# A change to a kernel

A Trainium2 kernel in raw Bass. Each change is traced through the code before it is run; then its result is given, and at the end why.

## The inputs

From the reference program:

~~~python
D_MODEL = 1024
BATCH = 1
SEQ = 128
DEPTH = 2
DEC_BATCH = 1
DEC_SEQ = 256
PAST_LEN = 128
GRID_W = 64
N_Q_HEADS = 8
N_KV_HEADS = 2
GQA_GROUP = N_Q_HEADS // N_KV_HEADS
HEAD_DIM = 64
AXIS_DIM = HEAD_DIM // 2
ATTN_WIDTH = N_Q_HEADS * HEAD_DIM
KV_WIDTH = N_KV_HEADS * HEAD_DIM
ROPE_THETA = 10000.0
Q_BLOCK = 128
HGRN_HEADS = 4
HGRN_K = 128
HGRN_V = 128
HGRN_WIDTH = HGRN_HEADS * HGRN_K
HGRN_CHUNK = 64
N_EXPERTS = 16
N_GROUPS = 4
EXPERTS_PER_GROUP = N_EXPERTS // N_GROUPS
TOP_K = 2
D_FF = 512
EPS = 1e-6
IN_WIDTHS = (ATTN_WIDTH, KV_WIDTH, KV_WIDTH, HGRN_WIDTH, HGRN_WIDTH, HGRN_WIDTH, HGRN_WIDTH, HGRN_WIDTH, D_MODEL, D_MODEL)
IN_COLS = ATTN_WIDTH + 2 * KV_WIDTH + 5 * HGRN_WIDTH + 2 * D_MODEL
kernel_name = 'hybrid_gqa_hgrn2_moe_diffusion_step'
F32 = jnp.float32
_drawn_inputs = setup_inputs
def setup_inputs(seed: int = 0) -> dict:
    key = jax.random.key(seed)
    ks = jax.random.split(key, 32)
    def nrm(k, shape, scale=1.0):
        return jax.random.normal(k, shape, F32) * scale
    return {
        'x_prompt': nrm(ks[0], (BATCH, SEQ, D_MODEL)),
        'x_sample': nrm(ks[1], (DEC_BATCH, DEC_SEQ, D_MODEL)),
        'cache_k': nrm(ks[2], (DEC_BATCH, DEPTH, N_KV_HEADS, PAST_LEN, HEAD_DIM)),
        'cache_v': nrm(ks[3], (DEC_BATCH, DEPTH, N_KV_HEADS, PAST_LEN, HEAD_DIM)),
        'state_fwd': nrm(ks[4], (DEC_BATCH, DEPTH, HGRN_HEADS, HGRN_K, HGRN_V), 0.5),
        'state_bwd': nrm(ks[5], (DEC_BATCH, DEPTH, HGRN_HEADS, HGRN_K, HGRN_V), 0.5),
        'c': nrm(ks[6], (DEC_BATCH, D_MODEL)),
        'c_ctx': nrm(ks[7], (D_MODEL,)),
        'norm1_w': 1.0 + nrm(ks[8], (DEPTH, D_MODEL), 0.02),
        'norm2_w': 1.0 + nrm(ks[9], (DEPTH, D_MODEL), 0.02),
        'w_mod': nrm(ks[10], (DEPTH, D_MODEL, 6 * D_MODEL), 0.5 * D_MODEL ** -0.5),
        'b_mod': nrm(ks[11], (DEPTH, 6 * D_MODEL), 0.02),
        'w_in': nrm(ks[12], (DEPTH, D_MODEL, IN_COLS), D_MODEL ** -0.5),
        'q_norm_w': 1.0 + nrm(ks[13], (DEPTH, HEAD_DIM), 0.02),
        'k_norm_w': 1.0 + nrm(ks[14], (DEPTH, HEAD_DIM), 0.02),
        'hgrn_lb_fwd': 1.0 + nrm(ks[15], (DEPTH, HGRN_WIDTH), 0.1),
        'hgrn_lb_bwd': 1.0 + nrm(ks[16], (DEPTH, HGRN_WIDTH), 0.1),
        'hgrn_norm_w': 1.0 + nrm(ks[17], (DEPTH, HGRN_V), 0.02),
        'w_br_attn': nrm(ks[18], (DEPTH, ATTN_WIDTH, D_MODEL), ATTN_WIDTH ** -0.5),
        'w_br_hgrn': nrm(ks[19], (DEPTH, HGRN_WIDTH, D_MODEL), HGRN_WIDTH ** -0.5),
        'w_out': nrm(ks[20], (DEPTH, D_MODEL, D_MODEL), D_MODEL ** -0.5),
        'w_router': nrm(ks[21], (D_MODEL, N_EXPERTS), D_MODEL ** -0.5),
        'b_router': nrm(ks[22], (N_EXPERTS,), 0.01),
        'w_exp_gate': nrm(ks[23], (DEPTH, N_EXPERTS, D_MODEL, D_FF), D_MODEL ** -0.5),
        'w_exp_up': nrm(ks[24], (DEPTH, N_EXPERTS, D_MODEL, D_FF), D_MODEL ** -0.5),
        'w_exp_down': nrm(ks[25], (DEPTH, N_EXPERTS, D_FF, D_MODEL), D_FF ** -0.5),
    }
def setup_inputs(seed=0):
    import zlib
    import numpy as np
    out = dict(_drawn_inputs(seed))
    spreads = {}
    factors = {'cache_k': 3.142,
     'state_fwd': 8.0,
     'state_bwd': 8.0,
     'norm1_w': 2.798,
     'q_norm_w': 8.0,
     'k_norm_w': 2.86,
     'hgrn_norm_w': 4.239}
    for name, (base, spread) in spreads.items():
        noise = np.random.default_rng([zlib.crc32(name.encode()), seed]).standard_normal(out[name].shape)
        drawn = base * np.exp(spread * noise) if base else spread * noise
        out[name] = __import__('jax').numpy.asarray(drawn.astype(out[name].dtype))
    for name, factor in factors.items():
        out[name] = (out[name] * factor).astype(out[name].dtype)
    return out
~~~

## The kernel

This version passes the check below. Parts that the changes do not touch are left out, as marked.

~~~python
from contextlib import ExitStack
import numpy as np
import concourse.bass as bass
from concourse import mybir
F32 = mybir.dt.float32
I32 = mybir.dt.int32
U8 = mybir.dt.uint8
ALU = mybir.AluOpType
ACT = mybir.ActivationFunctionType
AX = mybir.AxisListType
P = 128
D = 1024
KC = D // P
NT = 3
TOK = NT * P
DEPTH = 2
# ... lines 17 to 19 left out
NE, NG, EPG = 16, 4, 4
FF = 512
BLK = 64
# ... lines 23 to 25 left out
MAX_EXTRA = 12
YROWS = (NE + MAX_EXTRA) * BLK
XROWS = YROWS + BLK
FAR = 10000.0
NLOAD = NE - 2
XS = [len(range(s, NE, 3)) for s in (3, 4, 2)]
IDLE_TURN = 7
YS = [(NE + 1 - b) // 3 for b in range(3)]
MODS = 12
# ... lines 35 to 81 left out
def unit_slots(L):
# ... lines 83 to 85 left out
        held[s] = GROUP_NO[L, last_group(u)]
        slots.append(s)
# ... lines 88 to 94 stand in the diff
ATT_STEPS = 4 * NT
ATT_AT = {g: k for k, g in enumerate([("hq", 3)] + [("ff", h) for h in range(HH)] + [("fb", h) for h in range(HH)]
# ... lines 97 to 103 left out
Y0 = 16 * (MAX_EXTRA * BLK // P) // 3
V0 = 3
# ... lines 106 to 117 left out
    for cnd in range(2):
# ... lines 119 to 135 left out
def build(nc, a, o):
    y_prompt, y_sample, new_k, new_v, new_sf, new_sb = o
    mod_scr = nc.dram_tensor("mod_scr", [DEPTH, MODS, 2, 512], F32, kind="Internal").ap()
    part_scr = nc.dram_tensor("part_scr", [2, 4, 2, 512], F32, kind="Internal").ap()
    y_scr = nc.dram_tensor("y_scr", [YROWS, D], F32, kind="Internal").ap()
    x_scr = nc.dram_tensor("x_scr", [XROWS, D], F32, kind="Internal").ap()
    with ExitStack() as ctx:
        def sb(name, shape, dt=F32):
            return ctx.enter_context(nc.sbuf_tensor(name, shape, dt))
        def sem(name):
            return ctx.enter_context(nc.semaphore(name))
# ... lines 147 to 150 left out
        modb = sb("modb", [P, 3, 2, D])
# ... lines 152 to 154 left out
        gen = hT_gen[:, KC * TOK:KC * TOK + 9240]
# ... lines 156 to 176 left out
        half = sb("half", [P, 16])
# ... lines 178 to 184 left out
        S = ring[:, 4:6, :].rearrange("p a b -> p (a b)")
        Q = S[:, 0:1536].rearrange("p (t c) -> p t c", t=NT)
        sg = Q
# ... lines 188 to 196 left out
        MB = modb[:, 0:2].rearrange("p a b c -> p (a b c)")
# ... lines 198 to 204 left out
        Cflat = [gen[:, 4608:6156], gen[:, 6156:7704]]
        Cs = [c.rearrange("p (s t) -> p s t", s=SEG) for c in Cflat]
        v_rows = gen[:, 7704:9240].rearrange("p (t c) -> p t c", t=NT)
# ... lines 208 to 212 left out
        mergedS = gen[:, 4608:4608 + KC * TOK].rearrange("p (j t) -> p j t", j=KC)
        gs = gen[:, 2560:3328].rearrange("p (b t) -> p b t", b=2)
        wo_tmp = gen[:, 3328:4352].rearrange("p (b c) -> p b c", b=2)
        weights = [ring[:, s, :] for s in range(6)] + [MB, hT_gen[:, 0:4096], rows_nw[:, :]]
        off = [4096 - KC * TOK]
        def g(n):
            off[0] += n
# ... lines 220 to 242 stand in the diff
        pG = [ctx.enter_context(nc.psum_tensor(f"pG{i}", [P, 512], F32)) for i in range(2)]
        pS = ctx.enter_context(nc.psum_tensor("pS", [P, 2, 512], F32))
# ... lines 245 to 250 stand in the diff
        cst_ready = sem("cst_ready")
# ... lines 252 to 258 left out
        mod_stored = sem("mod_stored")
# ... lines 260 to 263 left out
        mc_evac = sem("mc_evac")
# ... lines 265 to 270 stand in the diff
        h_ready = sem("h_ready")
# ... lines 272 to 326 left out
        x_mid = sem("x_mid")
# ... lines 328 to 339 left out
        x_got = [sem(f"x_got{b}") for b in range(3)]
        xo_first = sem("xo_first")
# ... lines 342 to 344 left out
        e_gate = sem("e_gate")
        e_up = sem("e_up")
        e_silu = sem("e_silu")
        e_act = sem("e_act")
        e_aTp = sem("e_aTp")
        e_aT = sem("e_aT")
        e_down = sem("e_down")
        e_y = sem("e_y")
        e_ydma = [sem(f"e_ydma{b}") for b in range(3)]
        v_pe = sem("v_pe")
# ... lines 355 to 369 left out
        def loads_before(L, s):
            return sum(SLOT_LOADS[l][s] + EXPERT_LOADS[s] for l in range(L))
        def landed_n(L, name):
            n = UNIT_NO[L][name]
            s = UNIT_SLOT[L][n]
# ... lines 375 to 380 stand in the diff
            "mod": lambda L, i: (mod_evac, i + 1),
# ... lines 382 to 399 left out
        def bc(ap, shape, axis):
            return ap.unsqueeze(axis).broadcast_to(shape)
        @block.sync
        def _(sp):
# ... lines 404 to 410 left out
            ov = sp.alloc_register("sp_further")
            sp.reg_mov(ov, 0)
            def unit(L, name):
                s = UNIT_SLOT[L][UNIT_NO[L][name]]
                kind, i = name
                dst = ring[:, s, :].rearrange("p (k n) -> p k n", k=KC)
                if kind == "mod":
                    c0 = 512 * (i % MODS)
                    src = a["w_mod"][i // MODS].rearrange("(k p) n -> p k n", p=P)[:, :, c0:c0 + 512]
                elif kind == "wba" or kind == "wbh":
                    dst = ring[:, s, :].rearrange("p (k n) -> p k n", k=4)
                    src = a["w_br_attn" if kind == "wba" else "w_br_hgrn"][L].rearrange("(k p) n -> p k n", p=P)
                elif kind == "wo":
                    src = a["w_out"][L].rearrange("(k p) n -> p k n", p=P)[:, :, 512 * i:512 * (i + 1)]
                else:
                    width = 256 if kind == "kv" else 512
                    c0 = COL0[name]
# ... lines 428 to 441 stand in the diff
                count_further(e)
                sp.wait_ge(v_pe, sp.snap(ov) * 4 + (V0 - 2 if gate_and_up else V0))
            for L in range(DEPTH):
                for n, name in enumerate(MIX_UNITS[L]):
                    if n >= MIX_SLOTS:
                        sp.wait_ge(group, gno(L, last_group(MIX_UNITS[L][held_before(L, n)])) + 1)
                    elif L > 0:
                        if n == 0:
                            sp.wait_ge(e_down, L * NE - 2)
                            further_done(NE - 3)
                        if n == 1:
                            sp.wait_ge(e_down, L * NE)
                            count_further(NE - 2)
                            further_done(NE - 1)
                            sp.wait_ge(yg_in[NT - 1], 32 * L)
                    unit(L, name)
                    if (L, name) == (0, ("ff", 0)):
                        sp.wait_ge(zeroed, 1)
                        for i, r in enumerate(range(NE * BLK, YROWS, P)):
                            sp.dma_start(y_scr[r:r + P, :].rearrange("p (a c) -> p a c", a=4),
                                         bc(zeros, [P, 4, 256], 1)).then_inc((*e_ydma[0:2], v_dma)[i % 3], 16)
                        sp.dma_start(y_scr[(NE - 1) * BLK:NE * BLK, :].rearrange("p (a c) -> p a c", a=4),
                                     bc(zeros[0:BLK, :], [BLK, 4, 256], 1)).then_inc(x_zero, 16)
                        for r in range(0, XROWS - BLK, P):
                            sp.dma_start(x_scr[r:r + P, :].rearrange("p (a c) -> p a c", a=4),
                                         bc(zeros, [P, 4, 256], 1)).then_inc(x_zero, 16)
                        sp.dma_start(x_scr[XROWS - BLK:XROWS, :].rearrange("p (a c) -> p a c", a=4),
                                     bc(zeros[0:BLK, :], [BLK, 4, 256], 1)).then_inc(x_zero, 16)
                for slot in FIRST_EXPERTS[L]:
                    if slot < MIX_SLOTS:
                        last = max(n for n in range(NU[L]) if UNIT_SLOT[L][n] == slot)
                        sp.wait_ge(group, gno(L, last_group(MIX_UNITS[L][last])) + 1)
                    elif slot == MIX_SLOTS:
                        sp.wait_ge(o_T, NT * (L + 1))
                        if L == 0:
# ... lines 477 to 512 stand in the diff
                sp.wait_ge(x_done, NT * (DEPTH - 1) + t + 1)
# ... lines 514 to 518 left out
        def _(pool):
# ... lines 520 to 526 left out
            def load_mod(L, v, dst, s):
                for cnd in range(2):
                    src = bc(mod_scr[L, 2 * v:2 * v + 2, cnd, :], [P, 2, 512], 0)
                    pool.dma_start(modb[:, dst, cnd, :].rearrange("p (a n) -> p a n", a=2), src).then_inc(s, 16)
            def mean_root(s, n, stat0, width, done):
                pool.wait_ge(s, n)
                return pool.tensor_tensor(stat[:, stat0:stat0 + width], stat[:, stat0:stat0 + width],
                                          half[:, 0:width], ALU.pow).then_inc(done, 1)
# ... lines 535 to 537 left out
            for L in range(DEPTH):
                for t in range(NT):
                    mean_root(ms_done, 2 * NT * L + t + 1, t, 1, rstd_done)
                if L == 0:
                    pool.wait_ge(landed[3], 16)
                    for n, (dst, name, w) in enumerate(((qnw, "q_norm_w", HD), (knw, "k_norm_w", HD), (hnw, "hgrn_norm_w", HK))):
                        for l in range(DEPTH):
                            pool.dma_start(dst[:, l, :], a[name][l:l + 1, :].broadcast_to([P, w])).then_inc(small_in, 16)
# ... lines 546 to 607 left out
                for d, dst in ((0, E[0]), (1, W[0])):
                    pool.wait_ge(lv_mm, LEV_TILES * L + NT * (LEV_STEPS - 1 + d))
                    end = Cs[d][:, :, 128:129].broadcast_to([P, SEG, P])
                    pool.tensor_tensor(dst.rearrange("p (s t) -> p s t", s=SEG), end, Cs[d][:, :, 1 - d:129 - d],
                                       ALU.subtract).then_inc(fin_D, 1)
                for t in range(NT):
                    pool.wait_ge(sg_mul, NT * L + t + 1)
                    s4 = sg[:, t, :].rearrange("p (h v) -> p h v", h=HH)
                    pool.tensor_tensor(s4, s4, bc(hnw[:, L, :], [P, HH, HK], 1), ALU.mult).then_inc(sg_ready, 1)
                for t in range(NT):
                    mean_root(o_ms, NT * L + t + 1, 64 + 4 * t, HH, o_rstd)
                pool.wait_ge(mod_stored, 16 * (L + 1))
                load_mod(L, 2, 2, gate_in)
                pool.wait_ge(group, gno(L, ("wba", KC - 1)) + 1)
                pool.wait_ge(o_mm, NT * (L + 1))
                pool.wait_ge(st_ready, 4 * (L + 1))
                load_mod(L, 3, 0, mods_in)
# ... lines 625 to 632 stand in the diff
                    for c in range(2):
# ... lines 634 to 640 stand in the diff
                                                bass.IndirectOffsetOnAxis(ap=idx[:, c, t:t + 1], axis=0)
                                                ).then_inc(yg_in[t], 16)
        @block.scalar
        def _(act):
# ... lines 645 to 655 left out
            act.wait_ge(landed[0], 16)
# ... lines 657 to 668 left out
            def parts_store(m):
# ... lines 670 to 672 left out
                act.dma_start(part_scr[b].rearrange("q c n -> (q c) n"),
                              modb[0:P:16, 2, 0, 512 * b:512 * (b + 1)]).then_inc(part_out[b], 16)
# ... lines 675 to 680 left out
            def rows_store(L):
                act.wait_ge(mod_summed, L + 1)
                act.dma_start(mod_scr[L, MOD_FIRST:MODS].rearrange("u c (j i) -> (c j) u i", i=8),
                              mrow[:, :, :]).then_inc(mod_stored, 16)
# ... lines 685 to 715 left out
            def norm1_out(L, t):
                cnd = min(t, 1)
# ... lines 718 to 724 left out
            def norm2(L):
                for t in range(NT):
                    act.wait_ge(x_mid, 2 * NT * L + 2 * t + 2)
# ... lines 728 to 755 left out
            for L in range(DEPTH):
# ... lines 757 to 810 left out
                for t in range(NT):
                    ps = sync_group(L, ("g", t))
                    act.activation(sg[:, t, :], ps, ACT.Sigmoid).then_inc(sig_done, 1)
# ... lines 814 to 836 left out
                for d in range(2):
                    dst = (new_sf, new_sb)[d][0, L].rearrange("h k v -> k h v")
                    act.dma_start(dst, St_out[:, d, :, :]).then_inc(st_stored, 16)
# ... lines 840 to 854 left out
                act.activation(sc, bank[3][:, 0:NT * NE], ACT.Sigmoid).then_inc(rt_sc, 1)
                for hf in range(2):
                    act.wait_ge(e_gather, 2 * L + hf + 1)
                    act.copy(xT01[:, :, 4 * hf:4 * hf + 4, :],
# ... lines 859 to 870 stand in the diff
                    act.wait_ge(e_y, n + 2)
                    for hf in range(2):
                        act.dma_start(y_scr[bass.ds(p * (3 * BLK) + c * BLK, BLK), 512 * hf:512 * (hf + 1)],
                                      ysb[b][BLK * hf:BLK * (hf + 1), :]).then_inc(e_ydma[b], 16)
                    if load:
                        act.wait_ge(e_xTp, p * 3 + (NLOAD * L + c))
                        for hf in range(2):
# ... lines 878 to 884 stand in the diff
                        with act.Fori(0, more):
                            b = act.snap(further)
                            act.wait_ge(v_gate, b + 1)
                            act.activation(gsil, bank[6][:, 0:256], ACT.Silu).then_inc(v_act, 1)
                            row = act.snap(further_l, min_val=0, max_val=MAX_EXTRA - 1) * BLK + NE * BLK
                            for hf in range(2):
                                act.dma_start(xrow_o[BLK * hf:BLK * (hf + 1), :],
                                              x_scr[bass.ds(row + BLK, BLK), 512 * hf:512 * (hf + 1)]).then_inc(xo_got, 16)
                            act.wait_ge(v_dve, b * 4 + 5)
                            for hf in range(2):
                                act.dma_start(y_scr[bass.ds(row, BLK), 512 * hf:512 * (hf + 1)],
# ... lines 896 to 909 stand in the diff
                act.wait_ge(e_act, n + 1)
# ... lines 911 to 913 left out
                act.wait_ge(v_dma, act.snap(further) * 32 + Y0)
                act.wait_ge(xo_got, act.snap(further) * 32 + 1)
                act.sem_inc(y_all, 1)
                act.wait_ge(e_down, n + 1)
                act.copy(ysb[0], bank[1]).then_inc(e_y, 1)
# ... lines 919 to 921 left out
        def _(dve):
# ... lines 923 to 970 left out
            def mod_cols(m):
                l, v, k0 = m // MODS, m % MODS // 2, 4 * (m % 2)
                ps = sync_group(0, ("mc", m))[:, 0:8].rearrange("p (k c) -> p k c", c=2)
                dst = modT[:, l, v, k0:k0 + 4, :]
# ... lines 975 to 980 left out
            def mod_rows(L):
                for b in range(2):
                    dve.wait_ge(part_in[b], 16 * rows_before(MOD_LEV * (L + 2), b))
                dve.wait_ge(mod_stored, 16 * L)
# ... lines 985 to 993 left out
            def norm1_out(L, t):
                cnd = min(t, 1)
                dve.wait_ge(hT_made, 2 * NT * 2 * L + 2 * t + 1)
                for k in range(4):
                    ins = dve.tensor_scalar(hT[:, k, t * P:(t + 1) * P],
                                            bank[2 + 2 * t][:, P * k:P * (k + 1)],
                                            modT[:, L, 1, k, cnd:cnd + 1], modT[:, L, 0, k, cnd:cnd + 1],
# ... lines 1001 to 1007 left out
            def gated(t):
                y0 = results[:, t, 0, :]
                link(dve.tensor_tensor(y0, y0, modb[:, 2, min(t, 1), :], ALU.mult))
            def into_x(t, y):
                return dve.tensor_tensor(xs[:, t, :], xs[:, t, :], y, ALU.add)
            def last_added(L, t, hf):
                y0 = results[:, t, 0, 512 * hf:512 * (hf + 1)]
# ... lines 1015 to 1021 stand in the diff
                                            modb[:, 2, 0, 512 * hf:512 * (hf + 1)], ALU.mult)
                link(ins)
                link(into_x(0, last_y))
                pair(L, 0)
                gated(0)
                into_x(0, results[:, 0, 0, :]).then_inc(x_done, 1)
                pair(L, 1)
            def norm2(L, t):
# ... lines 1030 to 1034 left out
                x, scale, shift = (v.rearrange("p (c k) -> p c k", k=KC)
                                   for v in (xs[:, t, :], modb[:, 1, min(t, 1), :], modb[:, 0, min(t, 1), :]))
# ... lines 1037 to 1091 left out
            def fin(L, i, dst, src):
                dve.wait_ge(fin_E, 4 * L + i + 1)
                dve.tensor_tensor(dst, dst, src, ALU.mult).then_inc(fin_W, 1)
# ... lines 1095 to 1100 left out
            for L in range(DEPTH):
# ... lines 1102 to 1115 left out
                else:
                    combine_first(L - 1)
                    norm1_mean(L, 0)
# ... lines 1119 to 1127 stand in the diff
                        last_added(L - 1, 2, hf)
                    norm1_mean(L, 1)
                    gated(2)
# ... lines 1131 to 1181 left out
                for t in range(NT):
                    ps = sync_group(L, ("g", t))
                    dve.wait_ge(sig_done, (HH + NT) * L + HH + t + 1)
                    dve.tensor_tensor(sg[:, t, :], ps, sg[:, t, :], ALU.mult).then_inc(sg_mul, 1)
# ... lines 1186 to 1222 left out
                for t in range(NT):
# ... lines 1224 to 1226 left out
                    link(dve.tensor_tensor(o4, bank[O_BANK[t]].rearrange("p (h v) -> p h v", h=HH),
                                           bc(stat[:, 64 + 4 * t:68 + 4 * t], [P, HH, HK], 2), ALU.mult))
                    dve.tensor_tensor(orow[:, t, :], orow[:, t, :], sg[:, t, :], ALU.mult).then_inc(o_ready, 1)
                wba(L, 6)
                wba(L, 7)
                for j in range(KC):
                    ps = sync_group(L, ("wbh", j))
                    dve.wait_ge(gh_ready, KC * L + j + 1)
                    dve.tensor_tensor(gs[:, j % 2, :], ps[:, 0:TOK], gs[:, j % 2, :], ALU.mult).then_inc(wbh_done, 1)
# ... lines 1236 to 1242 stand in the diff
                    dve.tensor_tensor(wo_tmp[:, n % 2, :], ps, modb[:, 2, min(t, 1), 512 * i:512 * (i + 1)],
                                      ALU.mult).then_inc(wo_evac, 1)
                    dve.wait_ge(wo_evac, 2 * NT * L + n + 1)
                    x = xs[:, t, 512 * i:512 * (i + 1)]
                    dve.tensor_tensor(x, x, wo_tmp[:, n % 2, :], ALU.add).then_inc(x_mid, 1)
# ... lines 1248 to 1252 left out
                def xT_view(dst):
                    return dst.rearrange("p (a c) s -> p c a s", a=2)
# ... lines 1255 to 1295 left out
                dve.tensor_tensor(selm, oh0, oh1, ALU.add).then_inc(rt_sel, 1)
# ... lines 1297 to 1329 left out
                def activated(n):
                    dve.wait_ge(e_up, n + 1)
# ... lines 1332 to 1335 left out
                    dve.tensor_copy(aT_dst(aT), aT_src(5)).then_inc(e_aT, 1)
                def expert_of(p, c, turned=True):
                    activated(p * 3 + (L * NE + c))
                    if turned:
                        dve.wait_ge(e_xTp, p * 3 + (NLOAD * L + c))
                        dve.tensor_copy(xT_view(xT[(c + 1) % 3]), xT_src(4)).then_inc(e_xT, 1)
                    further_blocks(p * 3 + c, xT[c % 3])
                def further_blocks(e, x):
                    more = dve.value_load(nov[0:1, bass.ds(e, 1)], min_val=0, max_val=5)
                    with dve.If(more > 0):
                        with dve.Fori(0, more):
                            b = dve.snap(further)
                            dve.wait_ge(v_pe, b * 4 + 4)
                            dve.tensor_copy(xT_view(x), xT_src(7)).then_inc(v_dve, 1)
                            dve.wait_ge(v_pe, b * 4 + 5)
                            dve.wait_ge(v_act, b + 1)
                            dve.tensor_tensor(by_pairs(actb), pairs(bank[7][:, 0:256]), pairs(gsil),
                                              ALU.mult).then_inc(v_dve, 1)
                            dve.wait_ge(v_pe, b * 4 + 6)
                            dve.tensor_copy(aT_dst(aT_o), aT_src(6)).then_inc(v_dve, 1)
                            dve.wait_ge(v_pe, b * 4 + 7)
                            dve.wait_ge(v_dma, b * 32 + Y0)
                            dve.tensor_copy(y_o, bank[7]).then_inc(v_dve, 1)
                            dve.reg_add(further, further, 1)
                e = NE - 1
                link(dve.tensor_tensor(wlast.unsqueeze(2), t3(sc)[:, :, e:e + 1], t3(selm)[:, :, e:e + 1], ALU.mult))
                link(dve.tensor_tensor(wlast, wlast, wrec, ALU.mult))
                dve.wait_ge(e_gather, 2 * (L + 1))
                link(dve.tensor_tensor(Pm[:, :, :, :], iota.unsqueeze(1).unsqueeze(1).broadcast_to([P, NT, 2, BLK]),
                                       posm[:, :, e:e + 1].unsqueeze(3).broadcast_to([P, NT, 2, BLK]), ALU.is_equal))
                P3 = Pm.rearrange("p t e s -> p t (e s)")
                dve.tensor_tensor(P3, P3, bc(wlast, [P, NT, 2 * BLK], 2), ALU.mult).then_inc(last_onehot, 1)
# ... lines 1368 to 1378 stand in the diff
            for t in range(1, NT):
                if t > 1:
                    pair(DEPTH - 1, t)
                for hf in range(2):
                    last_added(DEPTH - 1, t, hf)
                gated(t)
                into_x(t, results[:, t, 0, :]).then_inc(x_done, 1)
        @block.tensor
        def _(pe):
            def transpose(out, in_, n=P):
                return pe.transpose(out, in_, ident[0:n, 0:n])
            def unit_in(L, name):
                s, n = landed_n(L, name)
                pe.wait_ge(landed[s], n)
# ... lines 1393 to 1516 left out
            def block64(dst_gate, dst_up, x, wg, wu):
                last = []
                for dst, w in ((dst_gate, wg), (dst_up, wu)):
                    if w is None:
# ... lines 1521 to 1527 stand in the diff
            def gather01(dst, hf):
                for k in range(4):
                    for t in range(NT):
# ... lines 1531 to 1538 stand in the diff
                return ins
            def turn(dst, src, n, c0=0):
                for c in range(c0, n):
                    ins = transpose(dst[:, P * c:P * (c + 1)], src[:, P * c:P * (c + 1)])
# ... lines 1543 to 1545 left out
            pe.sem_inc(v_pe, V0)
# ... lines 1547 to 1550 left out
            for L in range(DEPTH):
# ... lines 1552 to 1687 left out
                for t in range(NT + 1):
                    before = list(range(min(t, NT)))
                    for i, tt in enumerate(before):
                        ins = pe.matmul(bank[4][:, NE * t:NE * (t + 1)], ones, selm[:, NE * tt:NE * (tt + 1)],
                                        start=(i == 0), stop=(t == NT and i == NT - 1))
                    if t < NT:
                        ins = pe.matmul(bank[4][:, NE * t:NE * (t + 1)], tri, selm[:, NE * t:NE * (t + 1)],
# ... lines 1695 to 1700 left out
                for hf in range(2):
                    gather01(bank[4 * hf], hf).then_inc(e_gather, 1)
                pe.wait_ge(e_xT01, 2 * (L + 1))
# ... lines 1704 to 1741 stand in the diff
                            pe.wait_ge(xo_got, done * 32 + 1)
                            pe.wait_ge(v_dve, done * 4 + 1)
                            turn(bank[7], xrow_o, 4).then_inc(v_pe, 1)
                            pe.wait_ge(v_dve, done * 4 + 2)
                            block64(bank[6], None, x, wg, None).then_inc(v_gate, 1)
                            block64(None, bank[7], x, None, wu).then_inc(v_pe, 1)
                            pe.wait_ge(v_dve, done * 4 + 3)
                            turn(bank[6], actb, 2).then_inc(v_pe, 1)
                            pe.wait_ge(v_dve, done * 4 + 4)
                            down64(bank[7], aT_o, wd).then_inc(v_pe, 1)
# ... lines 1752 to 1772 stand in the diff
                        for u in range(2):
                            ins = pe.matmul(bank[2 + 2 * t + u], lastP[64 * u:64 * u + 64, t, :],
                                            ysb[0][64 * u:64 * u + 64, :], start=True, stop=True)
                        ins.then_inc(last_out, 1)
                expert_of(0, 0, False)
                pe.wait_ge(last_onehot, L + 1)
# ... lines 1779 to 1789 stand in the diff
        "w_br_hgrn", "w_out", "w_router", "b_router", "w_exp_gate", "w_exp_up", "w_exp_down"]
# ... lines 1791 to 1811 left out
~~~

## The check

Each version is built for the chip and then run in the instruction-level simulator with its race detector on. The run must end, and the outputs must be finite and agree with the reference within bounds. A version can fail by a data race, a semaphore race, a deadlock, NaN or inf, wrong values, a read of memory that it has not written, or a refusal by the build. The simulator fills memory that was never written with NaN and refuses most reads of bytes that still belong to an earlier tile.

## Change 1, to the kernel above

~~~diff
--- before.py
+++ after.py
@@ -88,7 +88,7 @@
     return slots, held
 UNIT_SLOT = [unit_slots(L)[0] for L in range(DEPTH)]
 SLOT_LOADS = [[UNIT_SLOT[L].count(s) for s in range(9)] for L in range(DEPTH)]
-EXPERT_LOADS = [6] * 3 + [5] * 6
+EXPERT_LOADS = [6] * 2 + [5] * 7
 FIRST_EXPERTS = [[4, 5] + sorted(range(MIX_SLOTS), key=lambda s: unit_slots(L)[1][s]) for L in range(DEPTH)]
 def held_before(L, n):
     return max(i for i in range(n) if UNIT_SLOT[L][i] == UNIT_SLOT[L][n])
@@ -220,23 +220,25 @@
             assert off[0] <= 9240
             return gen[:, off[0] - n:off[0]]
         Pm = g(NT * 2 * BLK).rearrange("p (t e s) -> p t e s", t=NT, e=2)
-        lastP = g(NT * P).rearrange("p (t n) -> p t n", t=NT)
-        xrow = [g(512) for _ in range(3)]
+        lastP = Pm.rearrange("p t e s -> p t (e s)")
+        xrow = [g(512), gen[:, 7192:7704], g(512)]
         xT01 = g(2 * KC * BLK).rearrange("p (e k s) -> p e k s", e=2, k=KC)
         xT = [xT01[:, 0], xT01[:, 1], g(KC * BLK).rearrange("p (k s) -> p k s", k=KC)]
         gsil, actb = g(256), g(256)
         aT = g(256).rearrange("p (k s) -> p k s", k=4)
-        ysb = [g(512) for _ in range(3)]
+        ysb = [g(512), g(512), gen[:, 7704:8216]]
         xrow_o = g(512)
-        aT_o = g(256).rearrange("p (k s) -> p k s", k=4)
+        aT_o = aT
         y_o = g(512)
         posm = g(NT * NE).rearrange("p (t e) -> p t e", t=NT)
         rlog = y_o[:, 0:TOK]
-        sc, sel, rank, top, oh0, oh1, selm, pos, t48, idxa = [g(NT * NE) for _ in range(10)]
+        sc, sel, rank, top, oh0, oh1, selm, pos, t48, idxa = [ysb[0][:, NT * NE * i:NT * NE * (i + 1)] for i in range(10)]
         cmp1, cmp2 = gsil[:, 0:192], actb[:, 0:192]
         gsum, grank, gb = g(12), g(12), g(12)
         cnt, novf, ovs, ob = g(16), g(16), g(16), g(16)
         idxf, wsum, wrec, wlast = g(6), g(NT), g(NT), g(NT)
+        assert off[0] <= 7192
+        spare = (modb[:, 2].rearrange("p a b -> p (a b)"), gen[:, 7192:9240])
         results = S[:, 0:2 * NT * D].rearrange("p (t c d) -> p t c d", t=NT, c=2)
         last_y = xT01.rearrange("p e k s -> p (e k s)")
         zeros = S[:, 7936:8192]
@@ -245,6 +247,8 @@
         pX = [ctx.enter_context(nc.psum_tensor(f"pX{i}", [P, 512], F32)) for i in range(4)]
         bank = [pG[0][:, :], pG[1][:, :], pS[:, 0, :], pS[:, 1, :]] + [x[:, :] for x in pX]
         landed = [sem(f"landed{s}") for s in range(9)]
+        spare_in = sem("spare_in")
+        down_half = sem("down_half")
         setup_in = sem("setup_in")
         prow_silu = sem("prow_silu")
         prow_T = sem("prow_T")
@@ -265,6 +269,7 @@
         y_scaled = sem("y_scaled")
         mods_in = sem("mods_in")
         gate_in = sem("gate_in")
+        gate2_in = sem("gate2_in")
         sq_done = sem("sq_done")
         ms_done = sem("ms_done")
         rstd_done = sem("rstd_done")
@@ -375,6 +380,21 @@
             return s, 16 * (loads_before(L, s) + UNIT_SLOT[L][:n].count(s) + 1)
         def landed_e(L, s, p):
             return 16 * (loads_before(L, s) + SLOT_LOADS[L][s]) + (p + 1) * 16
+        def slots_of(e):
+            if e < 2:
+                return 3 * e, 3 * e + 1, 3 * e + 2
+            return (9, 6, 7) if e == 2 else tuple((3 * (e % 3) + i - 1) % 9 for i in range(3))
+        def nth_load(e, i):
+            return e // 3 - 1 if e > 2 and slots_of(e)[i] == 8 else e // 3
+        def rows_of(w, k):
+            return w[:, :].rearrange("p (k n) -> p k n", k=k)
+        def gate_and_up(e):
+            sg, su, _ = slots_of(e)
+            wg = [rows_of(weights[sg], KC)[:, k, :] for k in range(KC)] if sg < 9 else \
+                [rows_of(x, 4)[:, k, :] for x in spare for k in range(4)]
+            return wg, [rows_of(weights[su], KC)[:, k, :] for k in range(KC)]
+        def down_of(e):
+            return rows_of(weights[slots_of(e)[2]], 4)
         def gno(L, name):
             return GROUP_NO[L, name]
         EVAC = {
@@ -428,14 +448,18 @@
                     dst = dst[:, :, 0:width]
                     src = a["w_in"][L].rearrange("(k p) n -> p k n", p=P)[:, :, c0:c0 + width]
                 sp.dma_start(dst, src).then_inc(landed[s], 16)
-            def expert(L, e, s0, part):
+            def expert(L, e, s, part):
                 if part < 2:
                     src = a[("w_exp_gate", "w_exp_up")[part]][L, e, :, :].rearrange("(p k) n -> p (k n)", p=P)
-                    dst = weights[s0 + part]
+                    dst = weights[s]
                 else:
                     src = a["w_exp_down"][L, e, :, :].rearrange("(a p c) n -> p a (c n)", a=2, p=P)
-                    dst = weights[s0 + part].rearrange("p (a m) -> p a m", a=2)
-                return sp.dma_start(dst, src).then_inc(landed[s0 + part], 16)
+                    dst = weights[s].rearrange("p (a m) -> p a m", a=2)
+                return sp.dma_start(dst, src).then_inc(landed[s], 16)
+            def token_rows(row, dst, s):
+                for hf in range(2):
+                    sp.dma_start(dst[BLK * hf:BLK * (hf + 1), :],
+                                 x_scr[row * BLK:(row + 1) * BLK, 512 * hf:512 * (hf + 1)]).then_inc(s, 16)
             def count_further(e):
                 sp.reg_add(ov, ov, sp.value_load(nov[0:1, bass.ds(e, 1)], min_val=0, max_val=5))
             def further_done(e, gate_and_up=False):
@@ -477,36 +501,63 @@
                             for s in (*e_ydma[0:2], v_dma):
                                 sp.wait_ge(s, Y0)
                             sp.wait_ge(x_zero, X0)
-                    expert(L, slot // 3, 3 * (slot // 3), slot % 3)
+                    expert(L, slot // 3, slot, slot % 3)
+                sp.wait_ge(x_mid, 2 * NT * (L + 1))
+                for hf in range(2):
+                    sp.dma_start(spare[hf], a["w_exp_gate"][L, 2, :, :].rearrange("(p h k) n -> p h (k n)", p=P, h=2)[:, hf, :]
+                                 ).then_inc(spare_in, 16)
                 sp.wait_ge(h_ready, NT * (2 * L + 2))
-                expert(L, 2, 6, 0)
+                expert(L, 2, 6, 1)
                 sp.wait_ge(rt_log, L + 1)
-                expert(L, 2, 6, 1)
+                expert(L, 2, 7, 2)
                 sp.wait_ge(route_ready, L + 1)
                 sp.wait_ge(e_gather, 2 * (L + 1))
                 sp.wait_ge(x_put, 16 * 2 * NT * (L + 1))
                 if L > 0:
                     sp.wait_ge(y_all, L)
                     sp.wait_ge(e_xTp, NLOAD * L)
-                for row, dst, s in ((NE, xrow_o, xo_first), *((e, xrow[e % 3], x_got[e % 3]) for e in (2, 3, 4))):
-                    for hf in range(2):
-                        sp.dma_start(dst[BLK * hf:BLK * (hf + 1), :],
-                                     x_scr[row * BLK:(row + 1) * BLK, 512 * hf:512 * (hf + 1)]).then_inc(s, 16)
-                expert(L, 2, 6, 2)
-                def behind(p, c):
-                    n, e, s0 = p * 3 + c, p * 3 + (c + 3), 3 * (c % 3)
-                    sp.wait_ge(e_gate, p * 3 + (L * NE + c + 1))
-                    further_done(n, gate_and_up=True)
-                    expert(L, e, s0, 0)
-                    sp.wait_ge(e_up, p * 3 + (L * NE + c + 1))
-                    expert(L, e, s0, 1)
-                    sp.wait_ge(e_down, p * 3 + (L * NE + c + 1))
+                token_rows(NE, xrow_o, xo_first)
+                token_rows(2, xrow[2], x_got[2])
+                expert(L, 3, 8, 0)
+                token_rows(3, xrow[0], x_got[0])
+                def behind(p, c, ahead=0):
+                    n = L * NE + c + 1
+                    follow = [(c + (3 * 3 + i + ahead) // 3, (i + ahead) % 3) for i in range(3)]
+                    sp.wait_ge(e_gate, p * 3 + n)
+                    further_done(p * 3 + c, gate_and_up=True)
+                    if c == 2:
+                        token_rows(4, xrow[1], x_got[1])
+                    else:
+                        e, part = follow[0]
+                        expert(L, p * 3 + e, slots_of(e)[part], part)
+                    e, part = follow[1]
+                    sp.wait_ge(e_up, p * 3 + n)
+                    expert(L, p * 3 + e, slots_of(e)[part], part)
+                    e, part = follow[2]
+                    sp.wait_ge(e_down, p * 3 + n)
                     sp.wait_ge(v_pe, sp.snap(ov) * 4 + V0)
-                    expert(L, e, s0, 2)
-                behind(0, 0)
-                with sp.Fori(0, 4) as p:
-                    for c in range(1, 4):
+                    expert(L, p * 3 + e, slots_of(e)[part], part)
+                for c in range(3):
+                    behind(0, c, 1 if c < 2 else 0)
+                with sp.Fori(0, 3) as p:
+                    for c in range(3, 6):
                         behind(p, c)
+                sp.wait_ge(e_gate, L * NE + NE - 3)
+                further_done(NE - 4, gate_and_up=True)
+                expert(L, NE - 1, slots_of(NE - 1)[0], 0)
+                sp.wait_ge(e_up, L * NE + NE - 3)
+                expert(L, NE - 1, slots_of(NE - 1)[1], 1)
+                sp.wait_ge(e_down, L * NE + NE - 3)
+                sp.wait_ge(v_pe, sp.snap(ov) * 4 + V0)
+                s = slots_of(NE - 1)[2]
+                src = a["w_exp_down"][L, NE - 1, :, :].rearrange("(a p c) n -> p a (c n)", a=2, p=P)
+                for hf in range(2):
+                    sp.dma_start(weights[s][:, 2048 * hf:2048 * (hf + 1)], src[:, hf, :]
+                                 ).then_inc((down_half, landed[s])[hf], 16)
+                sp.wait_ge(mod_stored, 16 * (L + 1))
+                for cnd in range(2):
+                    sp.dma_start(modb[:, 2, cnd, :].rearrange("p (a n) -> p a n", a=2),
+                                 bc(mod_scr[L, 10:12, cnd, :], [P, 2, 512], 0)).then_inc(gate2_in, 16)
             sp.wait_ge(x_done, NT * (DEPTH - 1) + 1)
             sp.dma_start(y_prompt[0], xs[:, 0, :]).then_inc(out_done, 16)
             for t in range(1, NT):
@@ -625,8 +676,6 @@
                 load_mod(L, 4, 1, mods_in)
                 for t in range(NT):
                     mean_root(ms_done, NT * (2 * L + 1) + t + 1, t, 1, rstd_done)
-                pool.wait_ge(x_mid, 2 * NT * (L + 1))
-                load_mod(L, 5, 2, gate_in)
                 pool.wait_ge(x_zero, X0)
                 pool.wait_ge(route_ready, L + 1)
                 for t in range(NT):
@@ -634,7 +683,7 @@
                         pool.indirect_dma_start(x_scr[:, :], bass.IndirectOffsetOnAxis(ap=idx[:, c, t:t + 1], axis=0),
                                                 hrow[:, t, :], None).then_inc(x_put, 16)
                 pool.wait_ge(y_all, L + 1)
-                pool.wait_ge(landed[1], landed_e(L, 1, NE // 3))
+                pool.wait_ge(landed[0], landed_e(L, 0, NE // 3))
                 for t in range(NT):
                     for c in range(2):
                         pool.indirect_dma_start(results[:, t, c, :], None, y_scr[:, :],
@@ -859,12 +908,14 @@
                              bank[4 * hf].rearrange("p (k e s) -> p e k s", k=4, e=2)).then_inc(e_xT01, 1)
                 act.wait_ge(route_ready, L + 1)
                 act.reg_mov(further_l, 0)
-                def expert_of(p, c, load=True):
+                def expert_of(p, c, load=True, first=False):
                     n = p * 3 + (L * NE + c)
                     b = c % 3
                     act.wait_ge(e_gate, n + 1)
                     act.wait_ge(e_act, n + 1)
                     act.activation(gsil, bank[2][:, 0:256], ACT.Silu).then_inc(e_silu, 1)
+                    if first and c == 2:
+                        further_blocks(c)
                     act.wait_ge(e_down, n + 1)
                     act.wait_ge(e_ydma[b], p * 32 + ((c // 3 + L * YS[b]) * 32 + YB[b]))
                     act.copy(ysb[b], bank[1]).then_inc(e_y, 1)
@@ -878,7 +929,8 @@
                             act.dma_start(xrow[(b + 1) % 3][BLK * hf:BLK * (hf + 1), :],
                                           x_scr[bass.ds(p * (3 * BLK) + (c + 4) * BLK, BLK),
                                                 512 * hf:512 * (hf + 1)]).then_inc(x_got[(b + 1) % 3], 16)
-                    further_blocks(p * 3 + c)
+                    if not (first and c == 2):
+                        further_blocks(p * 3 + c)
                 def further_blocks(e):
                     more = act.value_load(nov[0:1, bass.ds(e, 1)], min_val=0, max_val=5)
                     with act.If(more > 0):
@@ -896,14 +948,13 @@
                                               y_o[BLK * hf:BLK * (hf + 1), :]).then_inc(v_dma, 16)
                             act.reg_add(further, further, 1)
                             act.reg_add(further_l, further_l, 1)
-                expert_of(0, 0, False)
+                for c in range(3):
+                    expert_of(0, c, c > 0, True)
                 with act.Fori(0, 3) as p:
-                    for c in range(1, 4):
+                    for c in range(3, 6):
                         expert_of(p, c)
-                for c in range(1, 4):
-                    expert_of(3, c, c < 3)
-                for c in range(1, 3):
-                    expert_of(4, c, False)
+                for c in range(3, 6):
+                    expert_of(3, c, False)
                 further_blocks(NE - 1)
                 n = L * NE + NE - 1
                 act.wait_ge(e_gate, n + 1)
@@ -1015,7 +1066,7 @@
                 dve.wait_ge(last_out, NT * L + t + 1)
                 link(dve.tensor_tensor(y0, bank[2 + 2 * t + hf], y0, ALU.add))
             def combine_first(L):
-                dve.wait_ge(gate_in, 16 * 4 * (L + 1))
+                dve.wait_ge(gate2_in, 16 * 2 * (L + 1))
                 dve.wait_ge(last_out, NT * L + 1)
                 for hf in range(2):
                     ins = dve.tensor_tensor(last_y[:, 512 * hf:512 * (hf + 1)], bank[2 + hf],
@@ -1119,9 +1170,9 @@
                     last_added(L - 1, 1, 0)
                     norm1_rows(L, 0)
                     last_added(L - 1, 1, 1)
-                    gated(1)
                     dve.wait_ge(mc_evac, MOD_FIRST * (L + 1))
                     norm1_out(L, 0)
+                    gated(1)
                     into_x(1, results[:, 1, 0, :]).then_inc(x_done, 1)
                     pair(L - 1, 2)
                     for hf in range(2):
@@ -1236,7 +1287,7 @@
                     dve.wait_ge(wbh_done, KC * L + j + 1)
                     dve.tensor_tensor(mergedS[:, j, :], mergedT[:, j, :], gs[:, j % 2, :], ALU.add).then_inc(merged, 1)
                 norm_scale(L)
-                dve.wait_ge(gate_in, 16 * (4 * L + 2))
+                dve.wait_ge(gate_in, 16 * (2 * L + 2))
                 for n in range(2 * NT):
                     i, t = n % 2, n // 2
                     ps = sync_group(L, ("wo", n))
@@ -1368,11 +1419,11 @@
                 expert_of(0, 0, False)
                 dve.wait_ge(last_turned, L + 1)
                 dve.tensor_copy(lastP, bank[0][:, 0:NT * P].rearrange("p (t n) -> p t n", t=NT)).then_inc(last_weights, 1)
+                for c in range(1, 3):
+                    expert_of(0, c)
                 with dve.Fori(0, 4) as p:
-                    for c in range(1, 4):
+                    for c in range(3, 6):
                         expert_of(p, c)
-                for c in range(1, 3):
-                    expert_of(4, c)
                 further_blocks(NE - 1, xT[1])
                 activated(L * NE + NE - 1)
             combine_first(DEPTH - 1)
@@ -1521,7 +1572,7 @@
                         continue
                     for k in range(KC):
                         for hf in range(2):
-                            ins = pe.matmul(dst[64 * hf:64 * hf + 64, 0:256], x[:, k, :], w[:, k, 256 * hf:256 * (hf + 1)],
+                            ins = pe.matmul(dst[64 * hf:64 * hf + 64, 0:256], x[:, k, :], w[k][:, 256 * hf:256 * (hf + 1)],
                                             start=(k == 0), stop=(k == KC - 1))
                     last.append(ins)
                 return last[-1]
@@ -1531,8 +1582,10 @@
                         ins = pe.matmul(dst[:, P * k:P * (k + 1)], hrow[:, t, P * (4 * hf + k):P * (4 * hf + k + 1)],
                                         Pm[:, t, :, :].rearrange("p e s -> p (e s)"), start=(t == 0), stop=(t == NT - 1))
                 return ins
-            def down64(dst, x, w):
+            def down64(dst, x, w, half=None):
                 for k in range(4):
+                    if half is not None and k in half:
+                        pe.wait_ge(*half[k])
                     for hf in range(2):
                         ins = pe.matmul(dst[64 * hf:64 * hf + 64, :], x[:, k, :], w[:, k, 512 * hf:512 * (hf + 1)],
                                         start=(k == 0), stop=(k == 3))
@@ -1704,38 +1757,39 @@
                 def expert_of(p, c, turned=True):
                     n = p * 3 + (L * NE + c)
                     b = c % 3
-                    s0, nth = 3 * b, p + c // 3
-                    wg, wu = (weights[s0 + i].rearrange("p (k n) -> p k n", k=KC) for i in range(2))
-                    wd = weights[s0 + 2].rearrange("p (k n) -> p k n", k=4)
-                    pe.wait_ge(landed[s0], landed_e(L, s0, nth))
+                    sg, su, sd = slots_of(c)
+                    wg, wu = gate_and_up(c)
+                    if sg < 9:
+                        pe.wait_ge(landed[sg], p * 16 + landed_e(L, sg, nth_load(c, 0)))
+                    else:
+                        pe.wait_ge(spare_in, 32 * (L + 1))
                     pe.wait_ge(e_silu, n + 1)
                     block64(bank[2], None, xT[b], wg, None).then_inc(e_gate, 1)
-                    pe.wait_ge(landed[s0 + 1], landed_e(L, s0 + 1, nth))
+                    pe.wait_ge(landed[su], p * 16 + landed_e(L, su, nth_load(c, 1)))
                     pe.wait_ge(e_act, n + 1)
                     block64(None, bank[3], xT[b], None, wu).then_inc(e_up, 1)
                     if turned:
-                        pe.wait_ge(x_got[(b + 1) % 3], p * 32 + 32 * (XS[(b + 1) % 3] * L + 1))
+                        pe.wait_ge(x_got[(b + 1) % 3], p * 32 + 32 * (XS[(b + 1) % 3] * L + (c + 2) // 3))
                         turn(bank[4], xrow[(b + 1) % 3], 2)
                     pe.wait_ge(e_act, n + 2)
                     turn(bank[5], actb, 2).then_inc(e_aTp, 1)
                     if turned:
                         turn(bank[4], xrow[(b + 1) % 3], 4, 2).then_inc(e_xTp, 1)
                     pe.wait_ge(e_aT, n + 1)
-                    pe.wait_ge(landed[s0 + 2], landed_e(L, s0 + 2, nth))
+                    pe.wait_ge(landed[sd], p * 16 + landed_e(L, sd, nth_load(c, 2)))
                     pe.wait_ge(e_y, n + 1)
-                    down64(bank[1], aT, wd).then_inc(e_down, 1)
+                    down64(bank[1], aT, down_of(c)).then_inc(e_down, 1)
                     pe.wait_ge(route_ready, L + 1)
                     further_blocks(p * 3 + c, c, xT[b])
                     if turned:
                         pe.wait_ge(e_xT, p * 3 + (NLOAD * L + c))
                 def further_blocks(e, c, x, before=()):
-                    s0 = 3 * (c % 3)
-                    wg, wu = (weights[s0 + i].rearrange("p (k n) -> p k n", k=KC) for i in range(2))
-                    wd = weights[s0 + 2].rearrange("p (k n) -> p k n", k=4)
+                    wg, wu = gate_and_up(c)
+                    wd = down_of(c)
                     more = pe.value_load(nov[0:1, bass.ds(e, 1)], min_val=0, max_val=5)
                     with pe.If(more > 0):
                         for i in before:
-                                pe.wait_ge(landed[i], landed_e(L, i, NE // 3))
+                                pe.wait_ge(landed[slots_of(c)[i]], landed_e(L, slots_of(c)[i], nth_load(c, i)))
                         with pe.Fori(0, more):
                             done = pe.snap(further)
                             pe.wait_ge(xo_first, 32 * (L + 1))
@@ -1752,21 +1806,22 @@
                             pe.reg_add(further, further, 1)
                 def last_expert():
                     n = L * NE + NE - 1
-                    wg, wu = (weights[i].rearrange("p (k n) -> p k n", k=KC) for i in range(2))
-                    wd = weights[2].rearrange("p (k n) -> p k n", k=4)
-                    further_blocks(NE - 1, 0, xT[1], range(3))
-                    pe.wait_ge(landed[0], landed_e(L, 0, NE // 3))
+                    e = NE - 1
+                    sg, su, sd = slots_of(e)
+                    wg, wu = gate_and_up(e)
+                    further_blocks(e, e, xT[1], range(3))
+                    pe.wait_ge(landed[sg], landed_e(L, sg, nth_load(e, 0)))
                     pe.wait_ge(e_silu, n + 1)
                     block64(bank[2], None, xT[0], wg, None).then_inc(e_gate, 1)
-                    pe.wait_ge(landed[1], landed_e(L, 1, NE // 3))
+                    pe.wait_ge(landed[su], landed_e(L, su, nth_load(e, 1)))
                     pe.wait_ge(e_act, n + 1)
                     block64(None, bank[3], xT[0], None, wu).then_inc(e_up, 1)
                     pe.wait_ge(e_act, n + 2)
                     turn(bank[5], actb, 2).then_inc(e_aTp, 1)
                     pe.wait_ge(e_aT, n + 1)
-                    pe.wait_ge(landed[2], landed_e(L, 2, NE // 3))
                     pe.wait_ge(e_y, n + 1)
-                    down64(bank[1], aT, wd).then_inc(e_down, 1)
+                    down64(bank[1], aT, down_of(e), {0: (down_half, 16 * (L + 1)),
+                                                     2: (landed[sd], landed_e(L, sd, nth_load(e, 2)))}).then_inc(e_down, 1)
                     pe.wait_ge(last_weights, L + 1)
                     pe.wait_ge(e_y, n + 2)
                     for t in range(NT):
@@ -1779,11 +1834,11 @@
                 for t in range(NT):
                     ins = transpose(bank[0][:, P * t:P * (t + 1)], Pm[:, t, :, :].rearrange("p e s -> p (e s)"))
                 ins.then_inc(last_turned, 1)
+                for c in range(1, 3):
+                    expert_of(0, c)
                 with pe.Fori(0, 4) as p:
-                    for c in range(1, 4):
+                    for c in range(3, 6):
                         expert_of(p, c)
-                for c in range(1, 3):
-                    expert_of(4, c)
                 last_expert()
 _INS = ["x_prompt", "x_sample", "cache_k", "cache_v", "state_fwd", "state_bwd", "c", "c_ctx", "norm1_w", "norm2_w",
         "w_mod", "b_mod", "w_in", "q_norm_w", "k_norm_w", "hgrn_lb_fwd", "hgrn_lb_bwd", "hgrn_norm_w", "w_br_attn",
~~~

### Trace

1. Hunks, in order.
- `EXPERT_LOADS` becomes six loads for slots 0 and 1, five for the rest.
- Scratch: `lastP` aliases `Pm`; `aT_o` aliases `aT`; ten router tiles move into `ysb[0]`; `xrow[1]` and `ysb[2]` move to gen 7192 and 7704; `spare` covers `modb[:,2]` and gen 7192:9240.
- New semaphores: `spare_in`, `down_half`, `gate2_in`.
- `slots_of`, `nth_load`, `gate_and_up`, `down_of` rotate the weight slots.
- SP: expert 2's gate goes to spare, `behind` has a new order, expert 15's down is split, and SP loads the second gate.
- Pool: `load_mod(L, 5, 2, gate_in)` and its `x_mid` wait go; the gather waits on `landed[0]`.
- ACT: peeled trips; `further_blocks(2)` moves before the `ysb[2]` copy.
- DVE: gate waits change, `gated(1)` moves later, trips are peeled.
- PE: list weights, new landing counts, half waits in `down64`, new last expert.

2. Slot counts. Experts 0, 1, 2 use (0,1,2), (3,4,5), (9,6,7); 3, 4, 5 use (8,0,1), (2,3,4), (5,6,7), repeating to 15 = (8,0,1). Slot 0 gets experts 0,3,6,9,12,15 = 6, and slot 1 likewise. Slot 2 gets 0,4,7,10,13 = 5. Slot 8 gets 3,6,9,12,15 = 5. This matches `[6] * 2 + [5] * 7`. `nth_load(3,0)` is 0 on slot 8 and `nth_load(15,1)` is 5 on slot 0: right.

3. Space. `g` starts at 1024: Pm 1408, xrow[0] 1920, xrow[2] 2432, xT01 3456, xT[2] 3968, gsil/actb 4480, aT 4736, ysb 5760, xrow_o 6272, y_o 6784, posm 6832, then 36, 64 and 15 columns give 6947. `assert off[0] <= 7192` holds. Ten tiles of 48 are 480 of 512 columns.

4. SP trips. `behind(0,0,1)` gives (3,1), (3,2), (4,0): slots 0, 1, 2 after gate, up and down of expert 0. `behind(0,1,1)` gives slots 3, 4, 5. `behind(0,2)` gives rows of 4, then (5,1), (5,2) into 6, 7. In the loop p=0,c=3 loads expert 6 into 8, 0, 1; p=2,c=5 loads expert 14. The tail waits for `L * NE + NE - 3`, count 13, so expert 12 is done before 15 replaces it. `further_done` has covered 0 to 12, and the next layer adds 13, 14, 15. Down slots are also held by `sp.wait_ge(v_pe, sp.snap(ov) * 4 + V0)`. Closed.

5. Can spare be written too early? `mergedS` ends at gen 7680 and overlaps it; `modb[:,2]` is read by the `wo` multiplies. `sp.wait_ge(x_mid, 2 * NT * (L + 1))` follows both, since each `x_mid` follows a group's evacuation. Norm2's scratch is in left-out lines, so nothing is claimed there.

6. Does `xrow[1]` overwrite expert 2's gate? `token_rows(4, xrow[1], x_got[1])` follows e_gate 3 and `further_done(2, gate_and_up=True)`. Does `ysb[2]`? ACT runs `further_blocks(2)` first, and each trip waits for `v_gate`. PE reaches those blocks after expert 2's `e_down`, which of ACT's `ysb` copies needs only `e_y` n+1, expert 1's copy. No cycle. ACT could overwrite `gsil` before DVE reads it, but the extra silu follows `v_gate`, behind PE's wait for `e_act` n+2. Closed.

7. Row counts. Expert 1 turns xrow[2] with (c+2)//3 = 1; c=3 uses xrow[1] at 1; c=4 uses xrow[2] at 2, row 5, loaded by ACT at c=1; c=5 uses xrow[0] at 2. ACT's final load, p=2,c=5, is row 15. `e_xTp` counts 1, 2, 3 precede each refill. Closed.

8. Aliases. `Pm` is transposed into bank 0 before `last_turned`, and only then is `lastP` written. `aT_o` is written after `v_pe` b*4+6, behind PE's main `down64`; the Trainium skill (TensorE) states that matmuls start and complete in program order. DVE's wait for b*4+7 protects the next `aT` write. `sc` and `selm` are last read for `wlast`, before DVE enters expert 0, while ACT writes `ysb[0]` after that expert's `e_down`. Closed.

9. Gates. `gate_in` now receives 32 per layer, matching `16 * (2 * L + 2)`; `gate2_in` gets 32, matching `16 * 2 * (L + 1)`. SP overwrites `modb[:,2]` long after expert 2 and its further blocks. `gated(1)` still precedes `into_x(1, ...)`, and `norm1_out` does not name `modb[:,2]`.

10. Slot 8 holds expert 15's gate until e_gate 16. `combine_first` waits for `last_out`, which follows it on PE. Any earlier reload of `rows_nw` would be in left-out lines. Next-layer unit 0 loads after expert 13, whose slots are 2, 3, 4; unit 1 waits for all of `e_down`. `UNIT_SLOT[1][0]` itself is not printed.

11. Expert 15's down. SP writes weights[1] in two DMAs with `(down_half, landed[s])[hf]`. The main path waits for `down_half` at k=0 and `landed[1]` at k=2. Rows match: half a holds k=2a and 2a+1. The earlier `further_blocks(e, e, xT[1], range(3))` waits only for `landed[8]`, `landed[0]`, `landed[1]`, then `down64(bank[7], aT_o, wd)` reads k=0 and 1. Does anything cover the first half? No wait on `down_half` stands there. The Trainium skill (DMA) says that completion on one queue is not FIFO, so the second half's semaphore proves nothing about the first. This is unordered whenever `nov` for expert 15 is above 0.

12. Does that block run? 384 tokens with top 2 give 768 assignments, 48 per expert on average against `BLK = 64`. Expert 15 must exceed 64 in one of two layers. The shared modulation skews the counts, so this is possible but not forced; `nov` cannot be computed on paper. With `nov` zero, `with pe.If(more > 0)` skips the read, and the main path is fully guarded.

13. Weighing. The only fault found is conditional: a race on the first half of weights[1] in expert 15's further block. Every unconditional path closes. The riskiest access otherwise is the `ysb[2]` copy over spare, closed by `if first and c == 2: further_blocks(c)`. The forecast is a pass, with a substantial chance of a data race if expert 15 overflows.

Verdict before the run: it passes the check (chance of passing: 64 in 100).

### Result

The version passed the check. It also gave the right result on a Trainium2 chip.

## Why change 1 passed

A near version failed with a data race:

~~~text
RaceCondition: Single-core race (core 0)
WRITE(modb) without proper synchronization with prior op READ(modb) which is PE instruction #1181, but this WRITE is only synchronized with PE instructions through #1180. The current op is SDMA packets on HWDGE queue of SP (qSPDynamicHW) engines 0,1,2,3,4,5,6,7,8,9,10,11,12,13,14,15 (#82 on engine 0).
Prior Instruction I-7708 :  PE Matmult wait:S[e_act]>=3 out=[dt.float32@pS_set+512:[[1024, 64], [1, 256]]] in=[dt.float32@modb_set:[[6144, 128], [1, 256]], dt.float32@hT_gen_set+6528:[[12312, 128], [1, 64]]] start_tensor_calc=True stop_tensor_calc=False tile_size=(128, 64) tile_position=(0, 0) 
[cut]
~~~

From that version to this one (the hunks that bear on the fault; 5 others are left out):

~~~diff
--- before.py
+++ after.py
@@ -520,28 +521,33 @@
                 expert(L, 3, 8, 0)
                 token_rows(3, xrow[0], x_got[0])
-                def behind_gate(p, c):
-                    sp.wait_ge(e_gate, p * 3 + (L * NE + c + 1))
+                def behind(p, c, ahead=0):
+                    n = L * NE + c + 1
+                    follow = [(c + (3 * 3 + i + ahead) // 3, (i + ahead) % 3) for i in range(3)]
+                    sp.wait_ge(e_gate, p * 3 + n)
                     further_done(p * 3 + c, gate_and_up=True)
-                    expert(L, p * 3 + (c + 3), slots_of(c + 3)[1], 1)
-                def behind_up(p, c):
-                    sp.wait_ge(e_up, p * 3 + (L * NE + c + 1))
-                    expert(L, p * 3 + (c + 3), slots_of(c + 3)[2], 2)
-                def behind_down(p, c):
-                    sp.wait_ge(e_down, p * 3 + (L * NE + c + 1))
-                    sp.wait_ge(v_pe, sp.snap(ov) * 4 + V0)
-                    expert(L, p * 3 + (c + 4), slots_of(c + 4)[0], 0)
-                for c in range(3):
-                    behind_gate(0, c)
                     if c == 2:
                         token_rows(4, xrow[1], x_got[1])
-                    behind_up(0, c)
-                    behind_down(0, c)
+                    else:
+                        e, part = follow[0]
+                        expert(L, p * 3 + e, slots_of(e)[part], part)
+                    e, part = follow[1]
+                    sp.wait_ge(e_up, p * 3 + n)
+                    expert(L, p * 3 + e, slots_of(e)[part], part)
+                    e, part = follow[2]
+                    sp.wait_ge(e_down, p * 3 + n)
+                    sp.wait_ge(v_pe, sp.snap(ov) * 4 + V0)
+                    expert(L, p * 3 + e, slots_of(e)[part], part)
+                for c in range(3):
+                    behind(0, c, 1 if c < 2 else 0)
                 with sp.Fori(0, 3) as p:
                     for c in range(3, 6):
-                        behind_gate(p, c)
-                        behind_up(p, c)
-                        behind_down(p, c)
-                behind_gate(3, 3)
+                        behind(p, c)
+                sp.wait_ge(e_gate, L * NE + NE - 3)
+                further_done(NE - 4, gate_and_up=True)
+                expert(L, NE - 1, slots_of(NE - 1)[0], 0)
                 sp.wait_ge(e_up, L * NE + NE - 3)
+                expert(L, NE - 1, slots_of(NE - 1)[1], 1)
+                sp.wait_ge(e_down, L * NE + NE - 3)
+                sp.wait_ge(v_pe, sp.snap(ov) * 4 + V0)
                 s = slots_of(NE - 1)[2]
                 src = a["w_exp_down"][L, NE - 1, :, :].rearrange("(a p c) n -> p a (c n)", a=2, p=P)
~~~

The easiest place to break is SP refilling a weight slot that the current expert still reads. From expert 2 on, each gate or up reload must wait for the matmuls of the same kind in the expert it replaces. `slots_of(2)` is (9, 6, 7) and `slots_of(5)` is (5, 6, 7), so expert 5's up weights go into slot 6, `MB` inside `modb`, where expert 2's up weights lie.

The near version's `behind_gate(0, 2)` waited for `e_gate` 3 and for `further_done`, which waits on `v_pe` for further blocks and not on `e_up`, and then ran `expert(L, p * 3 + (c + 3), slots_of(c + 3)[1], 1)`. The message names `modb`, the SP queue, and a matmul with `S[e_act]>=3` into `pS_set+512`, which is bank[3]. Its other input, `hT_gen_set+6528`, is `xT[2]` (3072 + 3456). That is expert 2's up product in layer 0. The DMA was ordered only through #1180, likely the `e_gate` matmul, one before #1181.

Here `follow[1]` is (5, 1) and stands behind `sp.wait_ge(e_up, p * 3 + n)`. `follow[2]`, (5, 2) into slot 7, stands behind `e_down`. In the loop, expert 6 refills 8, 0, 1 behind expert 3's gate, up and down. The rule, no overwrite before the last reader has signalled, comes from the code and the message.

The trace in hindsight. Step 4 decided it. It lists the right slots, but for c=2 it gives (5,1) and (5,2) into 6 and 7 without testing their waits against expert 2; step 13 ranks `ysb[2]` as riskiest instead.

Step 11 is false in "the second half's semaphore proves nothing about the first". Both halves span 128 partitions, so k = 16, and the DMA page's strongly ordered increments follow every earlier write of their engine; a full `landed[1]` then covers the half issued first. The missing `down_half` wait remains in the passing version. Whether expert 15's further block ran is not shown, so neither run settles how the checker sees it.

Steps 5 and 10 left norm2's scratch, `rows_nw` and `UNIT_SLOT` to unprinted lines; the pass shows no fault there for this input.

To carry over, when weights rotate through slots across experts: list for every reload the slot's last reader and check that the reload waits for that matmul's semaphore or for that of a later matmul on PE, above all at the first expert whose slots differ from the old layout.
